# A change to a kernel

A Trainium2 kernel in Tile. Each change is traced through the code before it is run; then its result is given, and at the end why.

## The inputs

From the reference program:

~~~python
D_MODEL = 1024
BATCH = 1
SEQ = 256
DEPTH = 1
D_POOL = D_MODEL // 2
POOL_WINDOWS = (2, 4, 8, 16)
N_POOL_GROUPS = len(POOL_WINDOWS)
POOL_GROUP_DIM = D_POOL // N_POOL_GROUPS
V_HEAD_DIM = 64
N_HEADS = (D_MODEL // 2) // V_HEAD_DIM
D_ATTN = N_HEADS * V_HEAD_DIM
D_MIX = D_POOL + D_ATTN
QK_NOPE_DIM = 64
QK_ROPE_DIM = 32
QK_DIM = QK_NOPE_DIM + QK_ROPE_DIM
Q_LORA_RANK = D_MODEL // 4
KV_LORA_RANK = D_MODEL // 8
ROPE_THETA = 10000.0
Q_BLOCK = 128
D_IN_PROJ = D_POOL + Q_LORA_RANK + KV_LORA_RANK + QK_ROPE_DIM
N_EXPERTS = 32
TOP_K = 4
D_EXPERT = D_MODEL
SWIGLU_ALPHA = 1.702
SWIGLU_LIMIT = 7.0
MOE_BLOCK = 128
RMS_EPS = 1e-6
HEAD_DIM = 64
N_HEADS_2 = D_MODEL // HEAD_DIM
ML_HEADS = N_HEADS_2 // 4
FOX_HEADS = (N_HEADS_2 - ML_HEADS) // 2
MOBA_HEADS = N_HEADS_2 - ML_HEADS - FOX_HEADS
FOX_W = FOX_HEADS * HEAD_DIM
ML_W = ML_HEADS * HEAD_DIM
MOBA_W = MOBA_HEADS * HEAD_DIM
ML_CHUNK = 64
ML_CONV = 4
MOBA_BLOCK = 256
MOBA_TOPK = 3
ALIBI_MAX = 8.0
def setup_inputs(seed=0):
    out = dict(first_inputs(seed))
    for name, value in second_inputs(seed + 1).items():
        if name != "x":
            out[name + "_2"] = value
    return out
def setup_inputs(seed=0):
    import zlib
    import numpy as np
    out = dict(_drawn_inputs(seed))
    spreads = {}
    factors = {'b_gate_up': 8.0,
     'b_down': 8.0,
     'b_ada_2': 5.238,
     'norm1_g_2': 8.0,
     'norm2_g_2': 8.0,
     'fox_f_bias_2': 8.0,
     'fox_q_g_2': 8.0,
     'fox_k_g_2': 8.0,
     'ml_conv_b_2': 64.0,
     'ml_i_bias_2': 64.0,
     'ml_f_bias_2': 8.0,
     'ml_h_g_2': 53.041,
     'moba_q_g_2': 8.0,
     'moba_k_g_2': 8.0}
    for name, (base, spread) in spreads.items():
        noise = np.random.default_rng([zlib.crc32(name.encode()), seed]).standard_normal(out[name].shape)
        drawn = base * np.exp(spread * noise) if base else spread * noise
        out[name] = __import__('jax').numpy.asarray(drawn.astype(out[name].dtype))
    for name, factor in factors.items():
        out[name] = (out[name] * factor).astype(out[name].dtype)
    return out
~~~

## The kernel

This version passes the check below. Parts that the changes do not touch are left out, as marked.

~~~python
import math
from contextlib import contextmanager
import numpy as np
import concourse.bass as bass
import concourse.tile as tile
from concourse import mybir
from concourse._compat import with_exitstack
F32 = mybir.dt.float32
F32R = mybir.dt.float32r
BF = mybir.dt.bfloat16
I32 = mybir.dt.int32
U32 = mybir.dt.uint32
AF = mybir.ActivationFunctionType
OP = mybir.AluOpType
AX = mybir.AxisListType
PSUM = bass.MemoryType.PSUM
P = 128
T = 256
NT = 2
D = 1024
KD = 8
# ... lines 22 to 24 left out
NH = 8
FOX, ML, MOBA = 6, 4, 6
FF = 2816
EPS = 1e-6
# ... lines 29 to 31 left out
RING = 9
BIG = 4
RING_W = 2048
# ... lines 35 to 43 left out
def pack(inputs):
    arrays = {k: np.ascontiguousarray(v) for k, v in inputs.items()}
    cols = []
    for name, n in VECS:
        v = arrays.pop(name).reshape(-1)
        if v.size == 64:
            v = np.concatenate([v, v])
        cols.append(v.reshape(n, P).T)
    arrays["vecs"] = np.ascontiguousarray(np.concatenate(cols, axis=1))
# ... lines 53 to 60 stand in the diff
        self.dbg = dbg or {}
        self.const = ctx.enter_context(tc.tile_pool(name="const", bufs=1))
        self.ringp = ctx.enter_context(tc.tile_pool(name="ring", bufs=RING))
        self.depth = RING
        self.ps = ctx.enter_context(tc.tile_pool(name="ps", bufs=4, space=PSUM))
# ... lines 66 to 83 left out
    def nm(self, s):
        self.uid += 1
        return f"{s}_{self.uid}"
    def tl(self, pool, shape, tag, bufs=1, dt=F32):
        return pool.tile(shape, dt, name=self.nm(tag), tag=tag, bufs=bufs)
    def acc(self):
        return self.ps.tile([P, 512], F32, name=self.nm("acc"), tag="acc", bufs=4)
    def tr(self):
        return self.ps.tile([P, 512], F32, name=self.nm("tr"), tag="tr", bufs=4)
    def plan(self, key, src, shape):
        self.loads.append((key, src, shape))
    def pump(self):
        while self.issued < len(self.loads) and self.issued < self.released + self.depth:
            key, src, shape = self.loads[self.issued]
# ... lines 98 to 124 left out
    def chunk(self, key):
        return self.tiles[key]
    def free(self, n=1):
        self.released += n
        self.pump()
# ... lines 130 to 133 left out
    def vcol(self, name, i=0, n=1):
        o = COLS[name] + i
        return self.vt[:, o:o + n]
    def mm(self, out, l, r, start, stop):
        self.nc.tensor.matmul(out, lhsT=l, rhs=r, start=start, stop=stop, skip_group_check=True)
    def mm3(self, out, l, r, start, stop):
        self.mm(out, l[0], r[0], start, False)
        self.mm(out, l[1], r[0], False, False)
        self.mm(out, l[0], r[1], False, stop)
    def split(self, w, pin=False, pool=None, gain=None):
        nc = self.nc
        n = 1
        for d in w.shape[1:]:
            n *= d
        if pool is None:
            t = self.ringp.tile([P, RING_W], F32R, name=self.nm("wp"), tag="w", bufs=RING)
            hi, lo = t[:, :n], t[:, RING_W // 2:RING_W // 2 + n]
        else:
            hi, lo = (self.tl(pool, [P, 1024], t, 3, F32R)[:, :n] for t in ("wh", "wl"))
        if len(w.shape) == 3:
            hi, lo = (t.rearrange("p (a b) -> p a b", a=w.shape[1]) for t in (hi, lo))
        ins = []
        if gain is None:
            ins.append(nc.scalar.copy(hi, w))
            ins.append(nc.vector.tensor_tensor(lo, w, hi, op=OP.subtract))
        else:
            for i in range(w.shape[1]):
                ins.append(nc.scalar.activation(hi[:, i], w[:, i], AF.Copy, scale=gain[:, i:i + 1]))
                ins.append(nc.vector.scalar_tensor_tensor(lo[:, i], w[:, i], gain[:, i:i + 1], hi[:, i], op0=OP.mult,
                                                          op1=OP.subtract))
        if pin:
            for i in ins:
                self.tc.keep_in_program_order(i)
        return hi, lo
    def rsqrt_act(self, pool, v, tag, n=1):
# ... lines 169 to 171 left out
        nc.scalar.activation(r, v, AF.Ln, bias=self.eps, scale=1.0)
        nc.scalar.activation(r, r, AF.Exp, bias=0.0, scale=-0.5)
        nc.vector.tensor_scalar(v, v, EPS, None, op0=OP.add)
        if n == 1:
            nc.vector.scalar_tensor_tensor(t, r, v, r, op0=OP.mult, op1=OP.mult)
        else:
            nc.vector.tensor_tensor(t, r, r, op=OP.mult)
# ... lines 179 to 189 stand in the diff
            if n == 1:
                nc.vector.scalar_tensor_tensor(t, y, v, y, op0=OP.mult, op1=OP.mult)
            else:
                nc.vector.tensor_tensor(t, y, y, op=OP.mult)
                nc.vector.tensor_tensor(t, t, v, op=OP.mult)
            nc.vector.scalar_tensor_tensor(y, t, (3.0, 12.0, 768.0)[i], y, op0=OP.subtract, op1=OP.mult)
        return y
    def meansq(self, dst, src, n, scratch):
        self.nc.scalar.activation(scratch, src, AF.Square, bias=0.0, scale=1.0 / math.sqrt(n), accum_out=dst)
    def rows_T(self, src, nk, k0, tt, hi, lo):
        nc = self.nc
        for g in range(0, nk, 4):
# ... lines 202 to 208 left out
    def plan_loads(self):
        a = self.a
        w = a["w_in"].rearrange("l (k p) n -> p (l k) n", p=P)
        for k in range(0, KD, 4):
            self.plan(("w_r", k), w[:, k:k + 4, 512:928], [P, 4, 416])
        self.plan("bias", a["b_gate_up"].rearrange("l e n -> (l e) n"), [96, 2048])
        for k in range(0, KD, 4):
            self.plan(("w_u", k), w[:, k:k + 4, 0:512], [P, 4, 512])
        self.plan("w_q_b", a["w_q_b"].rearrange("l (k p) n -> p (l k) n", p=P), [P, 2, 768])
        self.plan("w_kv_b", a["w_kv_b"].rearrange("l p n -> p (l n)"), [P, 1024])
        self.plan("w_pool", a["w_pool"].rearrange("l g c d -> c (l g) d"), [P, 4, P])
        wo = a["w_out"].rearrange("l (k p) n -> p (l k) n", p=P)
        for k in range(0, KD, 2):
            self.plan(("w_out", k), wo[:, k:k + 2, :], [P, 2, 1024])
# ... lines 223 to 230 stand in the diff
        wg = a["w_gate_up"].rearrange("l e (k p) n -> p (l e) k n", p=P)
        wd = a["w_down"].rearrange("l e (k p) n -> p (l e) k n", p=P)
        for e in range(E):
            for k in range(KD):
                self.plan(("gu", e, k), wg[:, e, k, :], [P, 2048])
            for k in range(0, KD, 2):
                self.plan(("dn", e, k), wd[:, e, k:k + 2, :], [P, 2, 1024])
        w = a["w_in_2"].rearrange("l (k p) n -> p (l k) n", p=P)
        off = {"fq": (0, 384), "fk": (384, 384), "fv": (768, 390), "mqk": (1158, 512), "mv": (1670, 256),
               "mo": (1926, 264), "bq": (2190, 384), "bk": (2574, 384), "bv": (2958, 384)}
        for g in PROJ:
# ... lines 242 to 253 stand in the diff
            self.plan(("fg", b), w[:, :, b * 256:(b + 1) * 256], [P, KD, 256])
            self.plan(("fu", b), w[:, :, FF + b * 256:FF + (b + 1) * 256], [P, KD, 256])
            self.plan(("fd", b), wd[:, 2 * b:2 * b + 2, :], [P, 2, 1024])
    def constants(self):
        nc, a, c = self.nc, self.a, self.const
        self.eps = c.tile([P, 1], F32, name="eps")
        nc.vector.memset(self.eps, EPS)
        self.table(6)
        self.x = c.tile([P, NT, D], F32, name="x")
        xs = a["x"].rearrange("b (t p) d -> p (b t) d", p=P)
        for tt in range(NT):
            nc.sync.dma_start(self.x[:, tt, :], xs[:, tt, :])
# ... lines 266 to 271 left out
        self.ident = c.tile([P, P], F32, name="ident")
        nc.gpsimd.memset(self.ident, 1.0)
        nc.gpsimd.affine_select(self.ident, self.ident, pattern=[[1, P]], compare_op=OP.is_equal, fill=0.0, base=0,
                                channel_multiplier=-1)
    def constants2(self):
        nc, a, c = self.nc, self.a, self.const
        self.dist = ji = c.tile([P, T], F32, name="ji")
        nc.gpsimd.iota(ji, pattern=[[1, T]], base=0, channel_multiplier=-1, allow_small_or_imprecise_dtypes=True)
# ... lines 280 to 282 left out
        nc.vector.tensor_scalar(self.tri, ji[:, :P], 0.0, None, op0=OP.is_ge)
        self.stri = c.tile([P, P], F32, name="stri")
        nc.vector.tensor_scalar(self.stri, ji[:, :P], 0.0, None, op0=OP.is_gt)
        self.ones = c.tile([P, P], F32, name="ones")
        nc.vector.memset(self.ones, 1.0)
# ... lines 288 to 293 stand in the diff
        nc.gpsimd.iota(self.iota_c, pattern=[[1, CAP]], base=1, channel_multiplier=0, allow_small_or_imprecise_dtypes=True)
    def rope_tables(self, hp):
        g = self.nc.gpsimd
# ... lines 297 to 300 left out
        for i in range(16):
            g.tensor_scalar(ang[:, :, i], pf, float(np.float32(10000.0) ** np.float32(-i / 16.0)), None, op0=OP.mult)
        k = self.tl(hp, [P, NT, 16], "kk")
        t = self.tl(hp, [P, NT, 16], "kt")
# ... lines 305 to 344 left out
    def attention(self, pool, n, scores, bias_of, val, scale, finish, bank, between=None):
        nc = self.nc
        for h in range(0, n, 2):
            s = self.tl(pool, [P, 2, 384], "s", 2)
            m = self.tl(pool, [P, 4], "m", 3)
            r = self.tl(pool, [P, 2, 2], "sm", 3)
            t = self.tl(pool, [P, 2, 384], "pt", 2)
            for i in range(2):
                p = bank()
                scores(h + i, p)
                b = bias_of(h + i)
                nc.vector.tensor_tensor_reduce(out=s[:, i, :P], in0=p[:, :P], in1=b[:, P:], scale=scale, scalar=-3.0e38,
                                               op0=OP.add, op1=OP.max, accum_out=m[:, 2 * i:2 * i + 1])
                nc.vector.tensor_tensor_reduce(out=s[:, i, P:], in0=p[:, P:384], in1=b, scale=scale, scalar=-3.0e38,
                                               op0=OP.add, op1=OP.max, accum_out=m[:, 2 * i + 1:2 * i + 2])
                nc.vector.tensor_scalar(m[:, 2 * i:2 * i + 2], m[:, 2 * i:2 * i + 2], -1.0, None, op0=OP.mult)
                for a, b, j in ((0, P, 0), (P, 384, 1)):
                    nc.scalar.activation(s[:, i, a:b], s[:, i, a:b], AF.Exp, bias=m[:, 2 * i + j:2 * i + j + 1], scale=1.0,
                                         accum_out=r[:, j, i:i + 1])
            for i in range(2):
                p = self.tr()
                for j in range(3):
                    nc.tensor.transpose(p[:, j * P:(j + 1) * P], s[:, i, j * P:(j + 1) * P], self.ident)
                nc.scalar.copy(t[:, i, :], p[:, :384])
            nc.vector.reciprocal(r, r)
            p = self.tr()
            for i in range(2):
                v0, v1 = val(h + i, 0), val(h + i, 1)
                o = i * 64
                self.mm(p[:, o:o + 64], t[:, i, 0:P], v0, i == 0, True)
                self.mm(p[:, P + o:P + o + 64], t[:, i, P:2 * P], v0, False, False)
                self.mm(p[:, P + o:P + o + 64], t[:, i, 2 * P:], v1, False, True)
            if between:
                between()
            finish(h, p[:, :T].rearrange("p (t h d) -> p t h d", t=2, h=2), r[:, :, :, None].to_broadcast([P, 2, 2, 64]))
    def head(self):
        nc, c = self.nc, self.const
        tl = self.tl
        with self.tc.tile_pool(name="hp", bufs=1, reuse_waits="tile") as hp:
            scr = tl(hp, [P, D], "scr", 1, BF)
            Hh = self.big([P, KD, T], F32R)
            Hl = self.big([P, KD, T], F32R)
            ms = tl(hp, [P, NT], "msa")
            ET = mybir.EngineType
            ga = lambda k: self.vcol("g_attn_norm", k, 2)
            wr = lambda k: self.split(self.chunk(("w_r", k - k % 4))[:, k % 4:k % 4 + 2, :], pool=hp, gain=ga(k))
            with self.ordered(ET.Activation, ET.DVE):
# ... lines 392 to 394 left out
                ws = [wr(0), wr(2), wr(4)]
# ... lines 396 to 416 left out
            ms = tl(hp, [P, NT, 2], "msq")
# ... lines 418 to 435 left out
            qT = self.big([96, NH, T])
            kT = self.big([96, NH, T])
# ... lines 438 to 473 left out
            def scores(h, p):
# ... lines 475 to 480 left out
            def wout(k0, gain):
                for n in range(2):
                    ps = [self.acc(), self.acc()]
                    for k in range(k0, k0 + 4, 2):
                        w = self.chunk(("w_out", k))[:, :, n * 512:(n + 1) * 512]
                        w = self.split(w, False, hp, self.vcol(gain, k - k0, 2))
                        for tt in range(NT):
                            for j in range(2):
                                l = (Mh[:, k + j, tt * P:(tt + 1) * P], Ml[:, k + j, tt * P:(tt + 1) * P])
                                self.mm3(ps[tt], l, (w[0][:, j], w[1][:, j]), k + j == k0, k + j == k0 + 3)
                        if n:
                            self.free()
# ... lines 493 to 495 left out
                    yield
            def fill():
                yield from self.pool_out(hp, u, Mh, Ml, scr)
                yield from wout(0, "g_out_pool")
# ... lines 500 to 506 stand in the diff
            ms = tl(hp, [P, NT], "mso")
            for tt in range(NT):
                self.meansq(ms[:, tt:tt + 1], ya[:, tt, :], 512, scr[:, 0:512])
            r = self.rsqrt_act(hp, ms, "o", NT)
# ... lines 511 to 514 left out
            for _ in wout(4, "g_out_attn"):
                pass
            self.dump("x1", self.x)
    def pool_setup(self, hp):
        nc, tl, a = self.nc, self.tl, self.a
# ... lines 520 to 522 left out
        self.bp = bp = tl(hp, [1, 512], "bp")
# ... lines 524 to 540 left out
        nc, tl = self.nc, self.tl
# ... lines 542 to 550 left out
        for tt in range(NT):
            nc.scalar.activation(u[:, tt, :], pu[tt], AF.Copy, scale=rx[:, tt:tt + 1])
        return u
    def pool_out(self, hp, u, Mh, Ml, scr):
        nc, tl, mg = self.nc, self.tl, self.mg
# ... lines 556 to 569 left out
        for tt in range(NT):
# ... lines 571 to 573 left out
        ms = tl(hp, [P, NT], "msp")
        for tt in range(NT):
            self.meansq(ms[:, tt:tt + 1], yp[tt], 512, scr[:, 512:1024])
        r = self.rsqrt_act(hp, ms, "p", NT)
        for tt in range(NT):
            yps = tl(hp, [P, 512], "ht", 2)
            nc.vector.tensor_scalar(yps, yp[tt], r[:, tt:tt + 1], -0.5, op0=OP.mult, op1=OP.mult)
            self.rows_T(yps, 4, 0, tt, Mh, Ml)
        yield
    def ada_setup(self):
        nc, c = self.nc, self.const
        self.cs = c.tile([P, KD], F32, name="cs")
        v = self.vcol("c_2", 0, KD)
        nc.scalar.activation(self.cs, v, AF.Exp, bias=0.0, scale=-1.0)
        nc.vector.tensor_scalar(self.cs, self.cs, 1.0, None, op0=OP.add)
        nc.vector.reciprocal(self.cs, self.cs)
# ... lines 590 to 627 stand in the diff
        nc.vector.scalar_tensor_tensor(self.A1, self.mod[:, 8:16], 1.0, self.vcol("norm1_g_2", 0, KD), op0=OP.add,
                                       op1=OP.mult)
        self.qg = c.tile([P, 2], F32, name="qg")
        for i, n in enumerate(("fox", "moba")):
            nc.vector.scalar_tensor_tensor(self.qg[:, i:i + 1], self.vcol(n + "_q_g_2"), 0.125 * RS * RS,
                                           self.vcol(n + "_k_g_2"), op0=OP.mult, op1=OP.mult)
    def rowbc(self, dst, colsl, scale=1.0):
        nc = self.nc
        for n in range(2):
            p = self.tr()
            for j in range(4):
                k = n * 4 + j
                self.mm(p[:, j * P:(j + 1) * P], colsl[:, k:k + 1].to_broadcast([P, P]), self.ident, True, True)
            nc.scalar.activation(dst[:, n * 512:(n + 1) * 512], p, AF.Copy, scale=scale)
    def route(self, mp):
        nc, c, tl = self.nc, self.const, self.tl
# ... lines 644 to 649 left out
        pc, rs = [], []
        for tt in range(NT):
# ... lines 652 to 657 left out
            scr = tl(mp, [P, D], "gc", 1, BF)
            ms = tl(mp, [P, 1], "msf", 2)
# ... lines 660 to 663 left out
        for tt in range(NT):
# ... lines 665 to 673 left out
        for tt in range(NT):
# ... lines 675 to 685 left out
        for tt in range(NT):
# ... lines 687 to 694 left out
        for tt in range(NT):
            nc.vector.tensor_tensor(self.hl[:, tt, :], pc[tt], self.hh[:, tt, :], op=OP.subtract)
        for tt in range(NT):
# ... lines 698 to 707 left out
        for tt in range(NT):
# ... lines 709 to 732 left out
    def moe(self):
        nc, c, tl = self.nc, self.const, self.tl
        self.deepen(RING + BIG)
        with self.tc.tile_pool(name="mp", bufs=1, reuse_waits="tile") as mp:
# ... lines 737 to 776 left out
            def gate_up(e):
                g, i = divmod(e, GRP)
                pg, pu = self.acc(), self.acc()
                for k in range(KD):
                    w = self.chunk(("gu", e, k))
                    for d, o in ((pg, 0), (pu, 1024)):
                        for s in range(2):
                            nc.tensor.matmul(d[64 * s:64 * s + 64, :], lhsT=xg[g][:, k, i * CAP:(i + 1) * CAP],
                                             rhs=w[:, o + s * 512:o + (s + 1) * 512], start=k == 0, stop=False,
                                             skip_group_check=True)
                    self.free()
                for d, o in ((pg, 0), (pu, 1024)):
                    for s in range(2):
                        nc.tensor.matmul(d[64 * s:64 * s + 64, :], lhsT=self.selb[:, e:e + 1].to_broadcast([96, CAP]),
                                         rhs=self.bb[:, o + s * 512:o + (s + 1) * 512], start=False, stop=True,
                                         skip_group_check=True)
                pend[e] = self.swiglu(mp, pg, pu)
            def down(e):
# ... lines 795 to 801 left out
                for k in range(KD):
                    w = self.chunk(("dn", e, k - k % 2))
                    for s in range(2):
                        nc.tensor.matmul(pd[64 * s:64 * s + 64, :], lhsT=aT[:, k % 4, (k // 4) * 64:(k // 4) * 64 + 64],
                                         rhs=w[:, k % 2, s * 512:(s + 1) * 512], start=k == 0, stop=k == KD - 1,
                                         skip_group_check=True)
# ... lines 808 to 839 left out
            for e in range(E):
# ... lines 841 to 852 left out
                    scat_T(e // GRP + 1)
                if e == 2:
                    b_down()
# ... lines 856 to 861 stand in the diff
        nc = self.nc
        gc = mp.tile([P, 512], F32, name=self.nm("gc"), tag="gc", bufs=1)
        sg = mp.tile([P, 512], F32, name=self.nm("sg"), tag="sg", bufs=1)
        uc = mp.tile([P, 512], F32, name=self.nm("uc"), tag="uc", bufs=1)
        nc.vector.tensor_scalar(gc, pg, 7.0, None, op0=OP.min)
        nc.scalar.activation(sg, gc, AF.Tanh, scale=0.851)
# ... lines 868 to 871 left out
    def overflow(self, mp):
# ... lines 873 to 911 left out
        with tc.If(m > CAP):
            hT = self.tl(mp, [P, KD, T], "xg", 2)
            for tt in range(NT):
                h = self.tl(mp, [P, D], "Pg", 1)
                nc.vector.tensor_tensor(h, self.hh[:, tt, :], self.hl[:, tt, :], op=OP.add)
                for g in range(0, KD, 4):
                    p = self.tr()
                    for j in range(4):
                        nc.tensor.transpose(p[:, j * P:(j + 1) * P], h[:, (g + j) * P:(g + j + 1) * P], self.ident)
                    nc.vector.tensor_tensor(hT[:, g:g + 4, tt * P:(tt + 1) * P], p.rearrange("p (a b) -> p a b", a=4),
                                            self.vcol("g_ffn_norm", g, 4)[:, :, None].to_broadcast([P, 4, P]), op=OP.mult)
            self.hT2 = hT
            with tc.For_i(0, E, 1) as e:
# ... lines 925 to 949 stand in the diff
                        nc.scalar.activation(t[:, j, :], p[:, j * P:(j + 1) * P], AF.Identity,
                                             bias=sh[:, g + j:g + j + 1], scale=A[:, g + j:g + j + 1])
                    else:
                        nc.vector.tensor_scalar(t[:, j, :], p[:, j * P:(j + 1) * P], A[:, g + j:g + j + 1],
                                                sh[:, g + j:g + j + 1], op0=OP.mult, op1=OP.add)
                dh, dl = (d[:, g:g + 4, tt * P:(tt + 1) * P] for d in (Xh, Xl))
# ... lines 956 to 971 stand in the diff
            Xh = self.big([P, KD, T], F32R)
            Xl = self.big([P, KD, T], F32R)
# ... lines 974 to 1006 stand in the diff
                                        r[:, tt * FOX:(tt + 1) * FOX, None].to_broadcast([P, FOX, 64]), op=OP.mult)
                q = self.tr()
                for j in range(3):
                    nc.tensor.transpose(q[:, j * P:(j + 1) * P], sq[:, tt, j * P:(j + 1) * P], self.ident)
                qv = q[:, :384].rearrange("p (a b) -> p a b", a=3)
                if gain is None:
# ... lines 1013 to 1019 stand in the diff
            p = self.tr()
            for tt in range(NT):
                nc.tensor.transpose(p[:, tt * P:(tt + 1) * P], y[:, tt, :], self.ident)
            if gain is not None:
                t = tl([P, T], "yt", 2)
                nc.vector.tensor_scalar(t, p[:, :T], gain, None, op0=OP.mult)
            else:
                t = p[:, :T]
            nc.scalar.copy(Yh[:, k, :], t)
            nc.vector.tensor_tensor(Yl[:, k, :], t, Yh[:, k, :], op=OP.subtract)
# ... lines 1030 to 1032 left out
        fv = tl([P, NT, 384], "v")
        mo = tl([P, NT, 256], "mo")
# ... lines 1035 to 1073 left out
        sel = lambda i: self.ident[0:10, i:i + 1].to_broadcast([10, P])
        def qkmm(p, qT, kT, pr, b, last):
            q, k = qT[b:b + 64, pr], kT[b:b + 64, pr]
            self.mm(p[:, 0:P], q[:, 0:P], k[:, 0:P], True, last)
            self.mm(p[:, P:384], q[:, P:T], k, False, last)
        def add_row(p, i, start):
            self.mm(p[:, 0:P], sel(i), rT[:, 0:P], start, True)
            self.mm(p[:, P:384], sel(i), rT, False, True)
        def fin(k0):
            def f(h, p, r):
                y = tl([P, NT, P], "yp", 2)
# ... lines 1085 to 1105 stand in the diff
                            k = 4 * h + 2 * q + kk
                            lh, ll = (t[:, kk, c * P:(c + 1) * P] for t in s)
# ... lines 1108 to 1115 stand in the diff
            for c in range(4):
                y = qk[:, c, :]
                nc.vector.tensor_scalar(y, xc[:, c, 0:T], self.vcol("ml_conv_w_2", c), self.vcol("ml_conv_b_2", c),
                                        op0=OP.mult, op1=OP.add)
                for j in range(1, 4):
                    nc.vector.scalar_tensor_tensor(y, xc[:, c, j:j + T], self.vcol("ml_conv_w_2", 4 * j + c), y,
                                                   op0=OP.mult, op1=OP.add)
# ... lines 1123 to 1133 stand in the diff
            for h in range(ML):
                p = self.tr()
                add_row(p, 6 + h, True)
                s = tl([P, 384], "s", 2)
                g = gm[:, h, :]
                nc.vector.tensor_tensor_reduce(out=s[:, :P], in0=p[:, :P], in1=self.mask[:, P:], scale=1.0, scalar=0.0,
                                               op0=OP.add, op1=OP.max, accum_out=g[:, 0:1])
                nc.vector.tensor_tensor_reduce(out=s[:, P:], in0=p[:, P:384], in1=self.mask, scale=1.0, scalar=0.0,
# ... lines 1142 to 1149 left out
                self.mm(p[:, P:384], qk[b:b + 64, h // 2, P:T], qk[b:b + 64, 2 + h // 2, :], True, True)
# ... lines 1151 to 1153 left out
                p = self.tr()
                for j in range(3):
                    nc.tensor.transpose(p[:, j * P:(j + 1) * P], s[:, j * P:(j + 1) * P], self.ident)
                t = tl([P, 384], "pt", 2)
                nc.scalar.copy(t, p[:, :384])
                p = self.tr()
                v0, v1 = mv[:, 0, h * 64:(h + 1) * 64], mv[:, 1, h * 64:(h + 1) * 64]
# ... lines 1161 to 1167 stand in the diff
            nc.scalar.activation(em, em, AF.Exp, bias=0.0, scale=-1.0)
            nc.vector.scalar_tensor_tensor(den, den, -1.0, den, op0=OP.mult, op1=OP.max)
            nc.vector.tensor_tensor(den, den, em, op=OP.max)
# ... lines 1171 to 1177 left out
            r = self.rsqrt(bp, msn.rearrange("p h t -> p (h t)"), ML * NT, "n", 1.0 / 64)
            f = tl([P, ML, NT], "f")
            nc.vector.scalar_tensor_tensor(f, r.rearrange("p (h t) -> p h t", t=2), 0.5 * RS, den, op0=OP.mult,
# ... lines 1181 to 1236 stand in the diff
        nb = FF // 256
        act = {}
        def up(b):
            ps = [self.tr(), self.tr()]
            for i, key in enumerate((("fg", b), ("fu", b))):
                w = self.chunk(key)
                for q in range(2):
                    wh, wl = self.split(w[:, 4 * q:4 * q + 4, :])
                    for j in range(2):
                        o = ps[j][:, i * T:(i + 1) * T]
                        for kk in range(4):
# ... lines 1248 to 1253 left out
            al = self.tl(bp, [P, 2, T], ("qT0", "kT0")[b % 2], 1, F32R)
# ... lines 1255 to 1263 left out
        def down(b):
            w = self.chunk(("fd", b))
            ah, al = act.pop(b)
            ws = []
# ... lines 1268 to 1281 left out
        for tt in range(NT):
# ... lines 1283 to 1319 left out
~~~

## The check

Each version is built for the chip and then run in the instruction-level simulator with its race detector on. The run must end, and the outputs must be finite and agree with the reference within bounds. A version can fail by a data race, a semaphore race, a deadlock, NaN or inf, wrong values, a read of memory that it has not written, or a refusal by the build. The simulator fills memory that was never written with NaN and refuses most reads of bytes that still belong to an earlier tile. Tile gives a tile its slot at its first write; tiles of one tag take their slots in the order in which the code first writes them, while other ready work may be reordered; a deadlock over slots is found when the kernel is built. The race detector takes semaphore waits and drains, with what follows from them, as order. Queue order serves between TensorE's matmuls and transposes, except in the row-tile case below; on another engine it does not order a compute instruction's write after an earlier compute instruction's read, whatever the distance. It also counts as data races, when nothing orders them, two engines on one PSUM bank and 32-partition quadrant, reads included; two matmuls from different row tiles of one tiling mode into one bank and quadrant; and two Pool instructions in which different Q7 cores both read or both write the same 16 partitions, the cores being counted from each operand's start partition. A wait on an engine's compute instruction covers its earlier compute instructions. Most reads of SBUF or PSUM bytes last written under another tensor's name are refused, padding included.

## Change 1, to the kernel above

~~~diff
--- before.py
+++ after.py
@@ -53,8 +53,13 @@
     arrays["rowv"] = np.concatenate([arrays.pop(name).reshape(1, -1) for name in ROWS], axis=1)
     return arrays
 RS = -1.0 / 8192
-PROJ = ("fv", "mo", "fq", "fk", 6, "mqk", "mv", 4, "bq", "bk", "bv", 6)
+PROJ = ("fv0", 6, "fv1", 2, "mo0", "mo1", "fq0", "fq1", "fk0", "fk1", "mqk0", 2, "mqk1", 1, "mv0", 1, "mv1",
+        "bq0", "bq1", "bk0", "bk1", "bv0", "bv1")
+ADA = [(0, 2048, k, 1) for k in range(8)] + [(2048, 2048, k, 1) for k in range(8)] + [
+    (4096, 1024, k, 2) for k in range(0, 8, 2)] + [(5120, 1024, k, 2) for k in range(0, 8, 2)]
 ADA_EARLY = 8
+PIN = False
+NADA = 5
 class Net:
     def __init__(self, ctx, tc, a, out, dbg=None):
         self.tc, self.nc, self.a, self.out = tc, tc.nc, a, out
@@ -179,11 +184,12 @@
             nc.vector.tensor_tensor(t, t, v, op=OP.mult)
         nc.vector.scalar_tensor_tensor(t, t, 3.0, r, op0=OP.subtract, op1=OP.mult)
         return t
-    def rsqrt(self, pool, v, n, tag, scale=1.0):
+    def rsqrt(self, pool, v, n, tag, scale=1.0, eps=True):
         nc = self.nc
         y = self.tl(pool, [P, n], "rs" + tag, 2)
         t = self.tl(pool, [P, n], "rt" + tag, 2)
-        nc.vector.tensor_scalar(v, v, scale, EPS, op0=OP.mult, op1=OP.add)
+        if eps:
+            nc.vector.tensor_scalar(v, v, scale, EPS, op0=OP.mult, op1=OP.add)
         nc.vector.tensor_scalar(t.bitcast(I32), v.bitcast(I32), 1, None, op0=OP.arith_shift_right)
         nc.vector.tensor_scalar(y.bitcast(I32), t.bitcast(I32), -1.0, 1597463007.0, op0=OP.mult, op1=OP.add)
         for i in range(3):
@@ -223,8 +229,8 @@
         wa = a["w_ada_2"].rearrange("l (k p) n -> p (l k) n", p=P)
         def ada(n):
             for i in range(self.adap_n, self.adap_n + n):
-                g, k = divmod(i, KD)
-                self.plan(("ada", g, k), wa[:, k, g * 2048:(g + 1) * 2048], [P, 2048])
+                o, m, k, j = ADA[i]
+                self.plan(("ada", i), wa[:, k:k + j, o:o + m], [P, j, m])
             self.adap_n += n
         self.adap_n = 0
         ada(ADA_EARLY)
@@ -242,12 +248,13 @@
             if isinstance(g, int):
                 ada(g)
                 continue
-            o, n = off[g]
-            for h in range(2):
-                self.plan((g, h), w[:, 4 * h:4 * h + 4, o:o + n], [P, 4, n])
+            o, n = off[g[:-1]]
+            h = int(g[-1])
+            self.plan((g[:-1], h), w[:, 4 * h:4 * h + 4, o:o + n], [P, 4, n])
         w = a["w_out_2"].rearrange("l (k p) n -> p (l k) n", p=P)
         for k in range(0, KD, 2):
             self.plan(("wo2", k), w[:, k:k + 2, :], [P, 2, 1024])
+        ada(4)
         w = a["w_gate_up_2"].rearrange("l (k p) n -> p (l k) n", p=P)
         wd = a["w_down_2"].rearrange("l (k p) n -> p (l k) n", p=P)
         for b in range(FF // 256):
@@ -288,6 +295,7 @@
         self.mask = c.tile([P, T], F32, name="mask")
         nc.vector.memset(self.mask[:, :P], 0.0)
         nc.vector.tensor_scalar(self.mask[:, P:], ji[:, :P], 0.0, NEG, op0=OP.is_gt, op1=OP.mult)
+        nc.vector.tensor_scalar(ji, ji, -float(P), None, op0=OP.add)
         self.iota_e = c.tile([P, E], F32, name="iota_e")
         nc.gpsimd.iota(self.iota_e, pattern=[[1, E]], base=0, channel_multiplier=0, allow_small_or_imprecise_dtypes=True)
         self.iota_c = c.tile([P, CAP], F32, name="iota_c")
@@ -500,7 +508,7 @@
             f = fill()
             def between():
                 next(f)
-                self.ada_step(hp, 2)
+                self.ada_step(2)
             self.attention(hp, NH, scores, lambda h: self.mask, lambda h, kt: v[:, kt, h, :], 96.0 ** -0.5, finish,
                            self.acc, between)
             self.deepen(RING + 2)
@@ -590,38 +598,39 @@
         nc.vector.tensor_tensor(self.cs, self.cs, v, op=OP.mult)
         self.mod = c.tile([P, 48], F32, name="mod")
         self.mr = c.tile([P, 512], F32, name="mr")
-        self.adap = {}
         self.adan = 0
-    def ada_step(self, pool, n):
-        for _ in range(n):
-            self.ada(pool, *divmod(self.adan, KD))
-            self.adan += 1
-    def ada(self, pool, g, k):
-        nc = self.nc
-        if k == 0:
-            self.adap[g] = self.tr()
-        p = self.adap[g]
-        w = self.chunk(("ada", g, k))
-        for j in range(4):
-            i = nc.tensor.matmul(p[32 * j:32 * j + 32, :], lhsT=self.cs[:, k:k + 1].to_broadcast([P, 32]),
-                                 rhs=w[:, j * 512:(j + 1) * 512], start=k == 0, stop=k == KD - 1, skip_group_check=True,
-                                 tile_position=(0, 32 * j))
-            if j == 0:
-                self.tc.keep_in_program_order(i)
-        self.free()
-        if k == KD - 1:
-            nc.scalar.copy(self.mr, p)
-    def ada_finish(self, g):
-        nc = self.nc
+    def ada_step(self, n):
+        nc = self.nc
+        for i in range(self.adan, self.adan + n):
+            o, m, k, nk = ADA[i]
+            if k == 0:
+                self.adap = self.tr()
+            w = self.chunk(("ada", i))
+            for kk in range(k, k + nk):
+                for j in range(m // 512):
+                    ins = nc.tensor.matmul(self.adap[32 * j:32 * j + 32, :], lhsT=self.cs[:, kk:kk + 1].to_broadcast([P, 32]),
+                                           rhs=w[:, kk - k, j * 512:(j + 1) * 512], start=kk == 0, stop=kk == KD - 1,
+                                           skip_group_check=True, tile_position=(0, 32 * j))
+                    if kk == k and j == 0:
+                        self.tc.keep_in_program_order(ins)
+            self.free()
+            if k + nk == KD:
+                nc.scalar.copy(self.mr[:m // 16], self.adap[:m // 16])
+        self.adan += n
+    def ada_finish(self, o, m):
+        nc = self.nc
+        n = m // 512
         p = self.tr()
         for i in range(4):
-            nc.tensor.transpose(p[:, i * P:(i + 1) * P], self.mr[:, i * P:(i + 1) * P], self.ident)
-        nc.vector.tensor_tensor(self.mod[:, 16 * g:16 * g + 16].rearrange("p (j i) -> p i j", i=4),
-                                p.rearrange("p (i j x) -> p i j x", i=4, j=4)[:, :, :, 0],
-                                self.vcol("b_ada_2", 16 * g, 16).rearrange("p (j i) -> p i j", i=4), op=OP.add)
+            nc.tensor.transpose(p[:, i * 32 * n:(i + 1) * 32 * n], self.mr[:32 * n, i * P:(i + 1) * P],
+                                self.ident[:32 * n, :32 * n])
+        c = o // P
+        nc.vector.tensor_tensor(self.mod[:, c:c + 4 * n].rearrange("p (j i) -> p i j", i=4),
+                                p[:, :P * n].rearrange("p (i j x) -> p i j x", i=4, j=n)[:, :, :, 0],
+                                self.vcol("b_ada_2", c, 4 * n).rearrange("p (j i) -> p i j", i=4), op=OP.add)
     def late_constants(self):
         nc, c = self.nc, self.const
-        self.ada_finish(0)
+        self.ada_finish(0, 2048)
         self.gF = c.tile([P, D], F32, name="gF")
         nc.gpsimd.dma_start(self.gF, self.a["g_final"].rearrange("(o n) -> o n", o=1).to_broadcast([P, D]))
         self.A1 = c.tile([P, KD], F32, name="A1")
@@ -856,6 +865,8 @@
                 if e == 19:
                     scatter(e)
                     self.overflow(mp)
+            w = self.chunk(("fv", 0))
+            self.pre = [self.split(w[:, 2 * q:2 * q + 2, :], True) for q in range(2)]
             scatter(E - 1)
             self.dump("x2", self.x)
     def swiglu(self, mp, pg, pu):
@@ -925,25 +936,17 @@
                 n = nc.values_load(self.cnt[0:1, bass.ds(e, 1)], min_val=0, max_val=T)
                 with tc.If(n > CAP):
                     expert(e)
-    def norm_rows(self, bp, tag):
-        nc = self.nc
-        out = []
-        for tt in range(NT):
-            scr = self.tl(bp, [P, D], "ht", 2, BF)
-            ms = self.tl(bp, [P, 1], "ms" + tag, 2)
-            self.meansq(ms, self.x[:, tt, :], D, scr)
-            out.append(self.rsqrt(bp, ms, 1, tag))
-        return out
-    def modulate(self, bp, Xh, Xl, A, sh, tag):
-        nc = self.nc
-        rs = self.norm_rows(bp, tag)
-        for tt in range(NT):
-            xn = self.tl(bp, [P, D], "q4", 3)
-            nc.vector.tensor_scalar(xn, self.x[:, tt, :], rs[tt], RS, op0=OP.mult, op1=OP.mult)
-            for g in range(0, KD, 4):
+    def scaled_rows(self, dst, src, r):
+        nc = self.nc
+        nc.scalar.activation(dst[:, :512], src[:, :512], AF.Copy, scale=r)
+        nc.vector.tensor_scalar(dst[:, 512:], src[:, 512:], r, None, op0=OP.mult)
+    def modulate(self, bp, xn, Xh, Xl, A, sh):
+        nc = self.nc
+        for g in range(0, KD, 4):
+            for tt in range(NT):
                 p = self.tr()
                 for j in range(4):
-                    nc.tensor.transpose(p[:, j * P:(j + 1) * P], xn[:, (g + j) * P:(g + j + 1) * P], self.ident)
+                    nc.tensor.transpose(p[:, j * P:(j + 1) * P], xn[tt][:, (g + j) * P:(g + j + 1) * P], self.ident)
                 t = self.tl(bp, [P, 4, P], "ht", 2)
                 for j in range(4):
                     if j % 2:
@@ -956,16 +959,37 @@
                 nc.scalar.copy(dh, t)
                 nc.vector.tensor_tensor(dl, t, dh, op=OP.subtract)
     def block2(self):
-        nc, x = self.nc, self.x
+        nc, x, tl = self.nc, self.x, self.tl
+        ET = mybir.EngineType
         with self.tc.tile_pool(name="bp", bufs=1, reuse_waits="tile") as bp:
-            rs = self.norm_rows(bp, "z")
-            for tt in range(NT):
-                nc.vector.tensor_scalar(rs[tt], rs[tt], RS, None, op0=OP.mult)
-                nc.vector.scalar_tensor_tensor(x[:, tt, :], x[:, tt, :], rs[tt], self.gF, op0=OP.mult, op1=OP.mult)
+            scr = tl(bp, [P, D], "scr", 1, BF)
+            y = [tl(bp, [P, D], "q4", 3) for tt in range(NT)]
+            s = [tl(bp, [P, 4], "sz", 2) for tt in range(NT)]
+            v = [tl(bp, [P, 2], "vz", 2) for tt in range(NT)]
+            for tt in range(NT):
+                for h in range(2):
+                    sl = slice(h * 512, (h + 1) * 512)
+                    nc.vector.tensor_tensor(y[tt][:, sl], x[:, tt, sl], self.gF[:, sl], op=OP.mult)
+                    self.meansq(s[tt][:, h:h + 1], x[:, tt, sl], D, scr[:, sl])
+                    self.meansq(s[tt][:, 2 + h:3 + h], y[tt][:, sl], D, scr[:, sl])
+            r1 = []
+            for tt in range(NT):
+                nc.vector.tensor_tensor(v[tt], s[tt].rearrange("p (a b) -> p a b", a=2)[:, :, 0],
+                                        s[tt].rearrange("p (a b) -> p a b", a=2)[:, :, 1], op=OP.add)
+                nc.vector.tensor_scalar(v[tt][:, 0:1], v[tt][:, 0:1], EPS, None, op0=OP.add)
+                nc.vector.scalar_tensor_tensor(v[tt][:, 1:2], v[tt][:, 0:1], EPS, v[tt][:, 1:2], op0=OP.mult, op1=OP.add)
+                r = self.rsqrt(bp, v[tt], 2, "z", eps=False)
+                nc.vector.tensor_scalar(r, r, RS, None, op0=OP.mult)
+                xn = tl(bp, [P, D], "ht", 4)
+                self.scaled_rows(xn, y[tt], r[:, 1:2])
+                r1.append((xn, r))
+            for tt in range(NT):
+                nc.gpsimd.tensor_scalar(x[:, tt, :], y[tt], r1[tt][1][:, 0:1], None, op0=OP.mult)
             self.dump("xf", x)
             Xh = self.big([P, KD, T], F32R)
             Xl = self.big([P, KD, T], F32R)
-            self.modulate(bp, Xh, Xl, self.A1, self.mod[:, 0:8], "m")
+            self.ada_step(NADA)
+            self.modulate(bp, [r[0] for r in r1], Xh, Xl, self.A1, self.mod[:, 0:8])
             g2 = self.tl(bp, [P, D], "g2")
             self.mixer(bp, Xh, Xl, g2)
             self.dump("x3", x)
@@ -974,33 +998,55 @@
             A2 = self.tl(bp, [P, KD], "A2")
             nc.vector.scalar_tensor_tensor(A2, self.mod[:, 32:40], 1.0, self.vcol("norm2_g_2", 0, KD), op0=OP.add,
                                            op1=OP.mult)
-            self.modulate(bp, Xh, Xl, A2, self.mod[:, 24:32], "w")
+            scr = tl(bp, [P, D], "scr", 1, BF)
+            xn = []
+            for tt in range(NT):
+                s = tl(bp, [P, 2], "vz", 2)
+                v = tl(bp, [P, 1], "sz", 2)
+                for h in range(2):
+                    self.meansq(s[:, h:h + 1], x[:, tt, h * 512:(h + 1) * 512], D, scr[:, :512])
+                nc.vector.scalar_tensor_tensor(v, s[:, 0:1], EPS, s[:, 1:2], op0=OP.add, op1=OP.add)
+                r = self.rsqrt(bp, v, 1, "w", eps=False)
+                nc.vector.tensor_scalar(r, r, RS, None, op0=OP.mult)
+                xn.append(tl(bp, [P, D], "q4", 3))
+                self.scaled_rows(xn[tt], x[:, tt, :], r)
+            self.ada_step(4)
+            self.modulate(bp, xn, Xh, Xl, A2, self.mod[:, 24:32])
+            self.ada_finish(5120, 1024)
+            self.rowbc(g2, self.mod[:, 40:48], 0.5)
             self.ffn(bp, Xh, Xl, g2)
     def mixer(self, bp, Xh, Xl, g2):
         nc, x = self.nc, self.x
         def tl(shape, tag, bufs=1, dt=F32):
             return self.tl(bp, shape, tag, bufs, dt)
-        def xs(name, n):
-            p = [self.acc(), self.acc()]
+        def proj(name, n, p):
             for h in range(2):
                 w = self.chunk((name, h))
                 for q in range(2):
-                    s = self.split(w[:, 2 * q:2 * q + 2, :])
+                    s = self.pre.pop(0) if self.pre else self.split(w[:, 2 * q:2 * q + 2, :], PIN)
                     for kk in range(2):
                         k = 4 * h + 2 * q + kk
                         for tt in range(NT):
                             l = (Xh[:, k, tt * P:(tt + 1) * P], Xl[:, k, tt * P:(tt + 1) * P])
                             self.mm3(p[tt][:, :n], l, (s[0][:, kk, :], s[1][:, kk, :]), k == 0, k == KD - 1)
-                self.free()
+                    if q:
+                        self.free()
+                    yield
+        def xs(name, n):
+            p = [self.acc(), self.acc()]
+            for _ in proj(name, n, p):
+                pass
             return p
-        def heads_T(p, name, gain):
+        def take(gen, n):
+            for _ in range(n):
+                next(gen, None)
+        def heads_T(p, out, gain):
             ms = tl([P, 2 * FOX], "ms", 2)
             sq = tl([P, NT, 384], "sq")
             for tt in range(NT):
                 nc.scalar.activation(sq[:, tt, :], p[tt][:, :384], AF.Square, bias=0.0)
             nc.vector.tensor_reduce(out=ms, in_=sq.rearrange("p t (h d) -> p (t h) d", d=64), axis=AX.X, op=OP.add)
             r = self.rsqrt(bp, ms, 2 * FOX, "h", 1.0 / 64)
-            out = tl([P, 3, T], name)
             for tt in range(NT):
                 nc.vector.tensor_tensor(sq[:, tt, :].rearrange("p (h d) -> p h d", d=64),
                                         p[tt][:, :384].rearrange("p (h d) -> p h d", d=64),
@@ -1013,7 +1059,6 @@
                     nc.scalar.copy(out[:, :, tt * P:(tt + 1) * P], qv)
                 else:
                     nc.scalar.activation(out[:, :, tt * P:(tt + 1) * P], qv, AF.Copy, scale=gain)
-            return out
         Yh = self.big([P, KD, T], F32R)
         Yl = self.big([P, KD, T], F32R)
         def to_Y(k, y, gain=None):
@@ -1085,21 +1130,24 @@
                 nc.vector.tensor_tensor(y.rearrange("p t (h d) -> p t h d", h=2), p, r, op=OP.mult)
                 to_Y(k0 + h // 2, y)
             return f
-        def fox():
-            qT = heads_T(xs("fq", 384), "qT0", self.qg[:, 0:1])
-            kT = heads_T(xs("fk", 384), "kT0", None)
+        qT0, kT0, qT1, kT1 = (tl([P, 3, T], n) for n in ("qT0", "kT0", "qT1", "kT1"))
+        mv = tl([P, NT, 256], "mv")
+        bv = self.ringp.tile([P, RING_W], F32, name=self.nm("bv"), tag="w", bufs=RING)
+        bv = bv[:, :NT * 384].rearrange("p (a b) -> p a b", a=NT)
+        al = tl([P, MOBA, T], "al")
+        qk = tl([P, 4, T], "q4", 3)
+        def fox(between):
             def scores(h, p):
-                qkmm(p, qT, kT, h // 2, (h % 2) * 64, False)
+                qkmm(p, qT0, kT0, h // 2, (h % 2) * 64, False)
                 add_row(p, h, False)
-            self.attention(bp, FOX, scores, lambda h: self.mask, lambda h, kt: fv[:, kt, h * 64:(h + 1) * 64], 1.0, fin(0), self.tr,
-                           lambda: self.ada_step(bp, 2))
-        qk = tl([P, 4, T], "q4", 3)
+            self.attention(bp, FOX, scores, lambda h: self.mask, lambda h, kt: fv[:, kt, h * 64:(h + 1) * 64], 1.0, fin(0),
+                           self.tr, between)
         def conv():
             accs = [self.acc(), self.acc()]
             for h in range(2):
                 w = self.chunk(("mqk", h))
                 for q in range(2):
-                    s = self.split(w[:, 2 * q:2 * q + 2, :])
+                    s = self.split(w[:, 2 * q:2 * q + 2, :], PIN)
                     for c in range(4):
                         o = accs[c // 2][:, (c % 2) * T:(c % 2 + 1) * T]
                         for kk in range(2):
@@ -1108,8 +1156,10 @@
                             self.mm(o, lh, Xh[:, k, :], k == 0 and c % 2 == 0, False)
                             self.mm(o, lh, Xl[:, k, :], False, False)
                             self.mm(o, ll, Xh[:, k, :], False, k == KD - 1)
-                self.free()
-            xc = tl([P, 4, 4 + T], "al")
+                    if q:
+                        self.free()
+                    yield
+            xc = tl([P, 4, 4 + T], "xc")
             nc.gpsimd.memset(xc[:, :, 0:3], 0.0)
             for c in range(2):
                 nc.scalar.copy(xc[:, 2 * c:2 * c + 2, 3:3 + T], accs[c].rearrange("p (a b) -> p a b", a=2))
@@ -1123,11 +1173,7 @@
                 th = tl([P, T], "yt", 2)
                 nc.scalar.activation(th, y, AF.Tanh, scale=0.5)
                 nc.vector.scalar_tensor_tensor(y, th, 1.0, y, op0=OP.add, op1=OP.mult)
-        def mlstm():
-            p = xs("mv", 256)
-            mv = tl([P, NT, 256], "mv")
-            for tt in range(NT):
-                nc.scalar.copy(mv[:, tt, :], p[tt][:, :256])
+        def mlstm(between):
             num = tl([P, NT, ML, 64], "num")
             den = tl([P, ML, NT], "den")
             gm = tl([P, ML, NT], "gm")
@@ -1161,7 +1207,7 @@
                 self.mm(p[:, 0:64], t[:, 0:P], v0, True, True)
                 self.mm(p[:, 64:128], t[:, P:2 * P], v0, True, False)
                 self.mm(p[:, 64:128], t[:, 2 * P:], v1, False, True)
-                self.ada_step(bp, 1)
+                between()
                 nc.scalar.copy(num[:, :, h, :], p[:, 0:P].rearrange("p (a b) -> p a b", a=2))
             em = tl([P, ML, NT], "em")
             nc.vector.tensor_tensor(em, gm, cum[:, :, 6:10].rearrange("p t h -> p h t"), op=OP.add)
@@ -1181,56 +1227,80 @@
                                            op1=OP.mult)
             nc.vector.tensor_tensor(num, num, f.rearrange("p h t -> p t h")[:, :, :, None].to_broadcast([P, NT, ML, 64]),
                                     op=OP.mult)
-            y = tl([P, NT, 256], "mv")
+            y = mv
             nc.vector.scalar_tensor_tensor(y, mo, 1.0, num.rearrange("p t h d -> p t (h d)"), op0=OP.add, op1=OP.mult)
             for k in range(2):
                 to_Y(3 + k, y[:, :, k * P:(k + 1) * P], self.vcol("ml_h_g_2", k))
-        def moba():
-            qT = heads_T(xs("bq", 384), "qT1", self.qg[:, 1:2])
-            kT = heads_T(xs("bk", 384), "kT1", None)
-            p = xs("bv", 384)
-            bv = self.ringp.tile([P, RING_W], F32, name=self.nm("bv"), tag="w", bufs=RING)
-            bv = bv[:, :NT * 384].rearrange("p (a b) -> p a b", a=NT)
+        def moba(between):
+            self.attention(bp, MOBA, lambda h, p: qkmm(p, qT1, kT1, h // 2, (h % 2) * 64, True), lambda h: al[:, h, :],
+                           lambda h, kt: bv[:, kt, h * 64:(h + 1) * 64], 1.0, fin(5), self.tr, between)
+        def fill1():
+            yield from conv()
+            p = [self.acc(), self.acc()]
+            yield from proj("mv", 256, p)
+            for tt in range(NT):
+                nc.scalar.copy(mv[:, tt, :], p[tt][:, :256])
+        def fill2():
+            for name, dst, gain in (("bq", qT1, self.qg[:, 1:2]), ("bk", kT1, None)):
+                p = [self.acc(), self.acc()]
+                yield from proj(name, 384, p)
+                heads_T(p, dst, gain)
+            p = [self.acc(), self.acc()]
+            yield from proj("bv", 384, p)
             for tt in range(NT):
                 nc.scalar.copy(bv[:, tt, :], p[tt][:, :384])
-            al = tl([P, MOBA, T], "al")
-            jd = tl([P, T], "yt", 2)
-            self.tc.keep_in_program_order(nc.vector.tensor_scalar(jd, self.dist, -float(P), None, op0=OP.add))
-            for h in range(MOBA):
-                nc.vector.scalar_tensor_tensor(al[:, h, :], jd, 2.0 ** (-8.0 * (h + 1) / MOBA), self.mask,
-                                               op0=OP.mult, op1=OP.add)
-            self.attention(bp, MOBA, lambda h, p: qkmm(p, qT, kT, h // 2, (h % 2) * 64, True), lambda h: al[:, h, :],
-                           lambda h, kt: bv[:, kt, h * 64:(h + 1) * 64], 1.0, fin(5), self.tr,
-                           lambda: self.ada_step(bp, 2))
+        def slopes(n):
+            for h in range(n, n + 2):
+                i = nc.vector.scalar_tensor_tensor(al[:, h, :], self.dist, 2.0 ** (-8.0 * (h + 1) / MOBA), self.mask,
+                                                   op0=OP.mult, op1=OP.add)
+                self.tc.keep_in_program_order(i)
+        def wo():
+            po = [[self.acc(), self.acc()], [self.acc(), self.acc()]]
+            for i in range(0, KD, 2):
+                ws = []
+                for k in range(i, i + 2):
+                    w = self.chunk(("wo2", i))[:, k % 2, :]
+                    nc.gpsimd.tensor_tensor(w, w, g1, op=OP.mult)
+                    ws.append(self.split(w, PIN))
+                for tt in range(NT):
+                    for n in range(2):
+                        for k in range(i, i + 2):
+                            l = (Yh[:, k, tt * P:(tt + 1) * P], Yl[:, k, tt * P:(tt + 1) * P])
+                            self.mm3(po[tt][n], l, [t[:, n * 512:(n + 1) * 512] for t in ws[k - i]], k == 0, k == KD - 1)
+                self.free()
+                yield
+            for tt in range(NT):
+                for n in range(2):
+                    d = self.x[:, tt, n * 512:(n + 1) * 512]
+                    nc.vector.tensor_tensor(d, po[tt][n], d, op=OP.add)
         p_fv()
+        self.ada_step(2 * KD - self.adan)
         p_mo()
+        g1 = tl([P, D], "q4", 3)
+        self.ada_finish(2048, 2048)
+        self.rowbc(g1, self.mod[:, 16:24])
         gates()
-        fox()
-        conv()
-        mlstm()
-        g1 = tl([P, D], "q4", 3)
-        self.ada_finish(1)
-        self.rowbc(g1, self.mod[:, 16:24])
-        moba()
-        self.ada_finish(2)
-        self.rowbc(g2, self.mod[:, 40:48], 0.5)
-        po = [[self.acc(), self.acc()], [self.acc(), self.acc()]]
-        for i in range(0, KD, 2):
-            ws = []
-            for k in range(i, i + 2):
-                w = self.chunk(("wo2", i))[:, k % 2, :]
-                nc.gpsimd.tensor_tensor(w, w, g1, op=OP.mult)
-                ws.append(self.split(w))
-            for tt in range(NT):
-                for n in range(2):
-                    for k in range(i, i + 2):
-                        l = (Yh[:, k, tt * P:(tt + 1) * P], Yl[:, k, tt * P:(tt + 1) * P])
-                        self.mm3(po[tt][n], l, [t[:, n * 512:(n + 1) * 512] for t in ws[k - i]], k == 0, k == KD - 1)
-            self.free()
-        for tt in range(NT):
-            for n in range(2):
-                d = self.x[:, tt, n * 512:(n + 1) * 512]
-                nc.vector.tensor_tensor(d, po[tt][n], d, op=OP.add)
+        heads_T(xs("fq", 384), qT0, self.qg[:, 0:1])
+        heads_T(xs("fk", 384), kT0, None)
+        f1, f2 = fill1(), fill2()
+        step = iter(range(100))
+        def b1():
+            take(f1, 3)
+            if self.adan < 20:
+                self.ada_step(min(2, 20 - self.adan))
+        def b2():
+            n = next(step)
+            if n < 3:
+                slopes(2 * n)
+            take(f2, 3)
+        fox(b1)
+        take(f1, 9)
+        mlstm(b2)
+        take(f2, 20)
+        f3 = wo()
+        self.ada_finish(4096, 1024)
+        moba(lambda: take(f3, 1))
+        take(f3, 9)
     def ffn(self, bp, Xh, Xl, g2):
         nc = self.nc
         po = [[self.acc(), self.acc()], [self.acc(), self.acc()]]
~~~

### Trace

1. Hunks in order.
 - Constants: `PROJ` splits by half, and `ADA` has 8+8+4+4 = 24 entries.
 - `rsqrt`: gains `eps`.
 - `plan_loads`: new ada keys `("ada", i)` and a last `ada(4)`.
 - `constants2`: `dist` is shifted by -128.
 - `ada_step`/`ada_finish`: rewritten, touching tag "tr", `mr` and `mod`.
 - `moe`: two splits of fv0 are made early in ring tag "w" and kept in `self.pre`.
 - `modulate`, `scaled_rows`, `block2`: new tags "scr", "sz" and "vz", and "ht" with 4 buffers of [P, D] fp32.
 - `mixer`: `proj` is a generator; "xc" is separated from "al"; "mv", "al" and the qT/kT tiles are declared up front; fillers run inside the attentions; `bv` still takes a "w" slot.

2. Are the ada loads all planned and consumed? Planned: 8, then 6+2+2+1+1 = 12, then 4, total 24. Consumed: four `between` calls in the head times 2 = 8. `ada_step(NADA)` brings 13, and `2 * KD - self.adan` = 3 brings 16. `b1` gives 2+2 and stops at 20, and the last `ada_step(4)` reaches 24. Closed.

3. Is any chunk used before it is issued? With fv0 at position 0: ada 8..13 at 1..6, fv1 at 7, ada14/15 at 8/9, mo at 10/11, fq/fk at 12..15, mqk0 at 16, ada16/17 at 17/18, mqk1 at 19, ada18 at 20, mv0 at 21, ada19 at 22, mv1 at 23. The first `b1` uses mqk0 twice, frees it (released 17), then reads mqk1 at 19, which needs a depth of 3 or more. At fv1, released is 6 and position 7 is needed. The mismatch is at most two positions. A consumer that runs out of order delays nothing that it needs itself.

4. Generator counts. `fill1` has 4+4 yields. Three `b1` calls take 9, so the third reaches the `mv` copies and ends; `take(f1, 9)` is harmless. `fill2` has 12 yields. Four `b2` calls take 12, and `take(f2, 20)` runs the `bv` copy. `slopes(0)`, `slopes(2)`, `slopes(4)` cover six heads. `wo` yields 4 times: three in `moba`, the rest in `take(f3, 9)`. Closed.

5. Is the narrow ada right? m = 1024 gives j = 0, 1 and `self.mr[:m // 16]` = 64 rows. In `ada_finish`, n = 2: the transposes take `mr[:64, 128 cols]` with a 64x64 identity and write [128, 64] at i*64. The view (i=4, j=2, x=32) at x = 0 goes to `mod` columns c + 4j + i, with c = 32 or 40. The n = 4 form equals the old one. `A2` reads 32:40 after `ada_finish(4096, 1024)`, and `g2` reads 40:48 after the last finish. `start=kk == 0` clears only each 32-row quadrant's own bits, so four column tiles sharing a bank do not disturb one another. Closed.

6. PSUM slots. `adap` holds one of 4 "tr" banks while the attention rotates the other three. Score, transpose and value tiles are consumed in turn. "acc": a filler holds 2; `wo` holds 4, after `fill2` has been drained. No cycle is visible.

7. Algebra of the double norm. Let v0 = mean(x²)+EPS and v1 = mean(y²)+EPS·v0. The expression `(v0*EPS)+v1` gives this, since y = x·gF and normalising y/sqrt(v0) has mean-square mean(y²)/v0, plus EPS. r[:,1] = 1/sqrt(v1) yields the second norm directly, with RS undoing the rsqrt factor as before. `x` is overwritten by GpSimd from `y` and `r[:, 0:1]`, all in SBUF. The third norm adds EPS once. Closed. `dist - 128` is the old `jd`, and `self.dist` is printed with no other later reader.

8. Ring slots. `self.pre` keeps two "w" slots from the end of `moe` until `p_fv`, and `wo` inside `moba` holds two splits beside `bv`. With load depth d the peak is d+3 of 9, against d+2 in the old `wo`. The lines that set d after `self.deepen(RING + BIG)` are left out, so this cannot be closed either way.

9. "ht". `xn = tl(bp, [P, D], "ht", 4)` is alive for both tt while `modulate` asks `self.tl(bp, [P, 4, P], "ht", 2)`. Two slots would leave none for t; four serve. How a tag with two buffer counts is resolved is not printed. Size: four slots of the largest tile, 4 x 4096 = 16384 bytes, against 2 x 2048 earlier.

10. Space, since growth is 12288 (ht) + 2048 (scr) + 4160 (xc, [P,4,260]) = 18496 bytes per partition.
 - Ring: 9 x 8192 = 73728. The four [P, KD, T] tiles Xh, Xl, Yh, Yl: 32768. `RING + BIG` indicates that they lie beside the ring. Together 106496.
 - bp: scr 2048, q4 12288, ht 16384, g2 4096, sq 3072, four qT/kT 12288, mv 2048, al 6144, xc 4160, num 2048, v 3072, mo 2048, s 6144, pt 6144, yp 2048, yt 2048. Sum 86080.
 - const: x 8192, gF 4096, mr 2048, mask 1024, dist 1024, ident, tri, stri and ones 2048, iotas 384, mod 192, smaller tiles 128. Sum 19136.
 - Total 211712. bp small tiles (ms, rs/rt pairs, m, sm, sz, vz, gm, den, em, f) add about 1400: about 213100.

11. Test against the limit. The Trainium skill's SBUF page gives 224 KiB active less 16 KiB of descriptor scratch, about 208 KiB = 212992 bytes. Still uncounted are, among others, `vt` (b_ada 48, conv_w 16, norms and gains: over 100 columns, over 400 bytes), `rT` of 256 columns (1024), `cum`, and the rope or routing leftovers in const. The sum then stands near 214600, over by about 1.6 KB. The assumptions are that `tri` is fp32 like `stri` and that `big` has its own slots.

12. Does lifetime sharing rescue it? Tags reserve their slots for the pool's whole life. ht's 16 KB is needed only in the first `modulate`, but stays reserved through the mixer, beside xc and al. The older version, 18496 bytes smaller, fits, which matches that passing.

13. Races. `xc` memset on GpSimd and copies on ScalarE touch separate columns of a tracked tile. `y = mv` is written after the mv matmuls by a tracked dependency. `scr[:, :512]` is rewritten by ScalarE only, under tracked dependencies. `self.pre` data are written in `moe` before the matmuls of `p_fv`. Nothing is unordered.

14. Weighing. Values, indices and counts close. Three matters stay open, all met at build: the SBUF sum over the usable size (step 11), the two buffer counts for "ht", and ring depth (step 8), which would be a slot deadlock. The space sum rests on the most printed numbers, so a refusal for lack of space is the likeliest failure. The margin is small and the limit is given as approximate, so a pass stays quite possible. If it passes, the riskiest new access is the early use of ring slots by `self.pre`, closed by `self.pre.pop(0)` in the first `proj`.

Verdict before the run: the build refuses it (chance of passing: 42 in 100).

### Result

The version was refused by the build.

~~~text
AssertionError: In a pool, same tags must have the same bufs, align_bytes and offset, but bufs 2 != 4 or align_bytes 32 != 32 or offset None != None for ht
  line 1371, in build: n.block2()
  line 992, in block2: self.modulate(bp, [r[0] for r in r1], Xh, Xl, self.A1, self.mod[:, 0:8])
  line 950, in modulate: t = self.tl(bp, [P, 4, P], "ht", 2)
  line 93, in tl: return pool.tile(shape, dt, name=self.nm(tag), tag=tag, bufs=bufs)
~~~

## Trying a fix

Step 9 raised this: in pool `bp`, `xn` gives "ht" 4 buffers while `modulate` gives it 2, hence `bufs 2 != 4`; alignment and offset agree. Two live `xn` need homes outside "ht". The third "q4" slot and "g2", first written later, supply them without growing space.

~~~diff
--- before.py
+++ after.py
@@ -981,5 +981,5 @@
                 r = self.rsqrt(bp, v[tt], 2, "z", eps=False)
                 nc.vector.tensor_scalar(r, r, RS, None, op0=OP.mult)
-                xn = tl(bp, [P, D], "ht", 4)
+                xn = tl(bp, [P, D], ("q4", "g2")[tt], (3, 1)[tt])
                 self.scaled_rows(xn, y[tt], r[:, 1:2])
                 r1.append((xn, r))
~~~

Every printed "ht" tile of `bp` now has two buffers of 2048 bytes, and "q4" stays at 3 and "g2" at 1. Both `xn` die in the first `modulate`, before `g1`, `qk` or `g2` is first written. Against step 10, 12288 bytes are saved. Open risks are ring slots around `self.pre`, whose depth rests on left-out lines, and a fault the tag refusal hid. A pass is more likely than not. Chance of passing: 70 in 100.

The patched version passed the check.

The message names tag "ht" as the cause of the refusal, and the run shows that the patched version has no further fault that the check finds. Since the patch also saves 12288 bytes in "ht", the run cannot tell whether a lack of space stood behind the tag refusal. The patched version was not run on a chip. The patch cures the fault. It keeps all of the change and gives up only separate slots: the first write of `g2` now waits for the second `xn` to be released, and the third "q4" slot, free in the change as written, is held by the first `xn` until the first `modulate` has read it. The forecast's ring doubt rested on left-out lines.

## Why change 1 failed

All tiles of one tag in a pool must be requested with the same number of buffers, whatever their shapes. The rule comes from the message, and it is applied at the `pool.tile` call, before any slot is placed. The kernel before the change was protected because its printed "ht" requests in `bp`, the bf16 scratch in `norm_rows` and `t` in `modulate`, both passed 2.

On a chip. The build refuses this version, so no program exists and nothing reaches a chip.

The trace in hindsight. Step 9 set the two counts side by side but left them open, as their resolution "is not printed"; the message supplies the rule. The verdict was right by a cause that the run did not bear out.
Step 14 ranked wrongly: "a refusal for lack of space is the likeliest failure". The tag check came first, and no space message appeared. The sums 86080, 19136 and 211712 recount, but the total rests on left-out tiles and a guess about `big`. The overrun of about 1.6 KB was never tested, since the patched version uses 12288 bytes less in "ht". Step 8's ring depth rested on left-out lines. The patched version keeps that code and builds, so that deadlock doubt closes.

To carry over. When a change allocates under a tag already used in the same pool, including inside a called helper, compare the `bufs` argument at every such call, and the alignment and offset where they are given, before summing space, since the build refuses a difference in any of them.
